# A change to a kernel

A Trainium2 kernel in raw Bass. Each change is traced through the code before it is run; then its result is given, and at the end why.

## The inputs

From the reference program:

~~~python
D_MODEL = 1024
BATCH = 1
SEQ = 512
DEPTH = 2
DEC_BATCH = 8
DEC_SEQ = 1
PAST_LEN = 4096
PAGE_SIZE = 128
N_META = 16
CHUNK = 128
RET_HEADS = 4
RET_DK = 256
RET_DV = 512
RET_QK = RET_HEADS * RET_DK
RET_V = RET_HEADS * RET_DV
ROPE_BASE = 10000.0
RW_HEADS = 16
RW_N = 64
RW_C = RW_HEADS * RW_N
LORA_W = 64
LORA_A = 64
LORA_V = 32
LORA_G = 128
RWKV_IN = 3 * RW_C + LORA_W + LORA_A + LORA_G
C_IN = 2 * RET_QK + 2 * RET_V + RWKV_IN + 2 * D_MODEL
D_FF = ((8 * D_MODEL + 3 * 256 - 1) // (3 * 256)) * 256
NORM_EPS = 1e-6
LNX_EPS = 64e-5
kernel_name = 'retnet_rwkv7_parallel_hybrid_step'
_drawn_inputs = setup_inputs
def setup_inputs(seed: int = 0) -> dict:
    key = jax.random.key(seed)
    ks = jax.random.split(key, 32)
    f32 = jnp.float32
    def nrm(k, shape, scale):
        return jax.random.normal(k, shape, f32) * scale
    return {
        'x_prompt': nrm(ks[0], (BATCH, SEQ, D_MODEL), 1.0),
        'x_sample': nrm(ks[1], (DEC_BATCH, DEC_SEQ, D_MODEL), 1.0),
        'state_ret': nrm(ks[2], (DEPTH, DEC_BATCH, RET_HEADS, RET_DK, RET_DV), 0.3),
        'state_wkv': nrm(ks[3], (DEPTH, DEC_BATCH, RW_HEADS, RW_N, RW_N), 0.5),
        'state_shift': nrm(ks[4], (DEPTH, DEC_BATCH, RWKV_IN), 1.0),
        'meta_tokens': nrm(ks[5], (N_META, D_MODEL), 1.0),
        'norm_gain': 1.0 + nrm(ks[6], (DEPTH, 4, D_MODEL), 0.05),
        'w_in': nrm(ks[7], (DEPTH, D_MODEL, C_IN), D_MODEL ** -0.5),
        'w_ret_out': nrm(ks[8], (DEPTH, RET_V, D_MODEL), RET_V ** -0.5),
        'w_rwkv_out': nrm(ks[9], (DEPTH, RW_C, D_MODEL), RW_C ** -0.5),
        'w_out': nrm(ks[10], (DEPTH, D_MODEL, D_MODEL), D_MODEL ** -0.5),
        'rwkv_mu': jax.random.uniform(ks[11], (DEPTH, RWKV_IN), f32),
        'rwkv_w0': -2.0 + nrm(ks[12], (DEPTH, RW_C), 1.0),
        'rwkv_w2': nrm(ks[13], (DEPTH, LORA_W, RW_C), 0.5 * LORA_W ** -0.5),
        'rwkv_a0': nrm(ks[14], (DEPTH, RW_C), 0.1),
        'rwkv_a2': nrm(ks[15], (DEPTH, LORA_A, RW_C), 0.5 * LORA_A ** -0.5),
        'rwkv_g2': nrm(ks[16], (DEPTH, LORA_G, RW_C), LORA_G ** -0.5),
        'rwkv_kk': 0.85 + nrm(ks[17], (DEPTH, RW_C), 0.05),
        'rwkv_ka': 1.0 + nrm(ks[18], (DEPTH, RW_C), 0.05),
        'rwkv_rk': nrm(ks[19], (DEPTH, RW_C), 0.1),
        'rwkv_lnx_w': 1.0 + nrm(ks[20], (DEPTH, RW_C), 0.05),
        'rwkv_lnx_b': nrm(ks[21], (DEPTH, RW_C), 0.02),
        'rwkv_v0': 1.0 + nrm(ks[22], (DEPTH - 1, RW_C), 0.1),
        'rwkv_v1': nrm(ks[23], (DEPTH - 1, RW_C, LORA_V), RW_C ** -0.5),
        'rwkv_v2': nrm(ks[24], (DEPTH - 1, LORA_V, RW_C), 0.5 * LORA_V ** -0.5),
        'ffn_w1': nrm(ks[25], (DEPTH, D_MODEL, D_FF), D_MODEL ** -0.5),
        'ffn_w3': nrm(ks[26], (DEPTH, D_MODEL, D_FF), D_MODEL ** -0.5),
        'ffn_w2': nrm(ks[27], (DEPTH, D_FF, D_MODEL), D_FF ** -0.5),
    }
def setup_inputs(seed=0):
    import zlib
    import numpy as np
    out = dict(_drawn_inputs(seed))
    spreads = {}
    factors = {'rwkv_lnx_b': 3.514}
    for name, (base, spread) in spreads.items():
        noise = np.random.default_rng([zlib.crc32(name.encode()), seed]).standard_normal(out[name].shape)
        drawn = base * np.exp(spread * noise) if base else spread * noise
        out[name] = jnp.asarray(drawn.astype(out[name].dtype))
    for name, factor in factors.items():
        out[name] = (out[name] * factor).astype(out[name].dtype)
    return out
~~~

## The kernel

This version passes the check below. Parts that the changes do not touch are left out, as marked.

~~~python
import math
import numpy as np
import concourse.bass as bass
from concourse import mybir
F32 = mybir.dt.float32
F32R = mybir.dt.float32r
ALU = mybir.AluOpType
ACT = mybir.ActivationFunctionType
P = 128
DEPTH, D_MODEL, SEQ, N_META, NB = 2, 1024, 512, 16, 8
KT = D_MODEL // P
TP = SEQ + N_META
T = TP + NB
HALF = T // 2
NC = 5
L = 2 * math.ceil(TP / NC / 2)
CH = [(c * L, min(L, TP - c * L)) for c in range(NC)]
HB = TP // 2
RH, DK, DV = 4, 256, 512
WH, WN = 16, 64
# ... lines 21 to 27 left out
TAB = {}
# ... lines 29 to 33 left out
    TAB[_n] = (_at, _w)
    _at += _w
NTAB = _at
# ... lines 37 to 85 left out
class Count:
    def __init__(self, known):
        self.known = known
        self.per = dict(known.get("per", {}))
        self.now, self.sems, self.new = {}, {}, {}
    def add(self, name, event, by=1):
        self.now[name] = self.now.get(name, 0) + by
        assert event not in self.new, event
        self.new[event] = (name, self.now[name])
        return self.sems[name], by
    def after(self, *event):
        name, value = self.known.get(event, (next(iter(self.sems)), 1))
        return self.sems[name], value
# ... lines 99 to 102 left out
def program(nc, d, known):
    C = Count(known)
# ... lines 105 to 114 left out
        C.sems[n] = nc.alloc_semaphore(n)
# ... lines 116 to 137 left out
    arena = sb("arena", 6 * KT * T)
# ... lines 139 to 142 left out
    tab = sb("tab", NTAB)
    par = sb("par", NPAR)
    lora = sb("lora", 4 * 1024 + KT * 32)
    low = sb("low", 2 * T)
    gd = sb("gd", T)
    rows = sb("rows", 3 * KT * NC + KT * NB)
    ps = nc.alloc_psum_tensor("ps", [P, 8, 512], F32)[:]
    def tb(name, rows_=P):
        a, w = TAB[name]
        return tab[0:rows_, a:a + w]
# ... lines 153 to 190 left out
    r_, k_, v_, w_, a_, kk_ = six
    tmp = [cut(yy, i * 540, 540) for i in range(7)]
# ... lines 193 to 195 left out
    mats = {}
    for n in ("X", "D", "AT", "DT", "Gak", "Grb", "Grk"):
        mats[n] = cut(xx, at, 8, L, rows_=L); at += 8 * L
# ... lines 199 to 225 left out
    def slot(name):
        return slots.get(name, 0)
# ... lines 228 to 232 left out
    def tensor_engine(pe):
        with pe.Fori(0, DEPTH) as l:
            state = {"tile": 0, "use": 0}
            order = []
            def take(name):
                n = state["use"]
                state["use"] += 1
                order.append(name)
                new_slots[name] = n % 4
                if n >= 4:
                    pe.wait_ge(*C.after("free", order[n - 4]))
                return n % 4
            def mm(phase, ins, *event):
                ins.then_inc(*C.add(f"pe_{phase}", event))
                C.new["tiles before", event] = state["tile"]
            def dense(phase, name, rhs, kt, ready=None):
                s = take(name)
                high, low_ = rhs
                for i in range(kt):
# ... lines 252 to 256 left out
                    if t % GROUP == 0:
                        pe.wait_ge(*C.after("w low", g))
# ... lines 259 to 268 left out
                    C.new["tiles before", ("mm", name)] = state["tile"]
# ... lines 270 to 292 left out
            for h in range(RH):
# ... lines 294 to 296 left out
                for c2 in range((NC + 1) // 2):
                    s = take(("vt", h, c2))
                    for c in range(min(2, NC - 2 * c2)):
                        c0, n = CH[2 * c2 + c]
# ... lines 301 to 304 left out
                for c4 in range(2):
                    s = take(("kt", h, c4))
                    for c in range(4 * c4, min(4 * c4 + 4, NC)):
                        for i in range(2):
                            a = (c % 2) * DK + i * P
                            c0, n = CH[c]
# ... lines 311 to 335 left out
                def query(b):
                    s = new_slots["so", h, b]
                    pe.wait_ge(*C.after("state", h, b))
                    for i in range(4):
                        for j in range(2):
                            ins = pe.matmul(ps[:, 2 * s, i:i + 1], st[b % 4][:, j, i * P:(i + 1) * P],
                                            q[:, j, TP + b:TP + b + 1], start=(j == 0), stop=(j == 1))
                    mm("ret", ins, "sample out", h, b)
# ... lines 344 to 350 left out
                for i in range(4):
                    s = take(("pv", h, i))
                    for j in range(NC):
                        if i == 0:
                            pe.wait_ge(*C.after("scores", h, j))
                        for half in range(2):
# ... lines 357 to 359 left out
                            n = CH[j][1]
# ... lines 361 to 363 left out
                    mm("ret", ins, "mm", ("pv", h, i))
# ... lines 365 to 367 left out
                s = take(("st", h))
                pe.wait_ge(*C.after("k rows", h))
                for i in range(2):
                    for c in range(NC):
                        n = CH[c][1]
                        ins = pe.matmul(ps[:, 2 * s + i, :], k_tok[0:n, c, i * P:(i + 1) * P], v_tok[0:n, c, :],
                                        start=(c == 0), stop=(c == NC - 1))
                mm("ret", ins, "mm", ("st", h))
                pe.wait_ge(*C.after("o square sum", h, 3))
                small("ret", ("on", h), [tb("mean_v")], [o_sq[:, 0, :]])
            for b in range(KT // 2):
                dense("mix", ("gw", b), xp, KT)
            for b in range(KT):
                dense("mix", ("gr", b), xp, KT)
                dense("mix", ("ro", b), split_o, 16, (lambda i: ("o low", i)) if b == 0 else None)
            for b in range(KT // 2, KT):
                dense("mix", ("gw", b), xp, KT)
            for b in range(2):
                dense("wkv", ("rw", 24 + b), xp, KT)
            for b in range(KT):
                dense("wkv", ("rw", 16 + b), xp, KT)
            pe.wait_ge(*C.after("lora in"))
            dense("wkv", ("rw", 8), xp, KT)
            pe.wait_ge(*C.after("shifted", 23))
            v1 = cut(lora, 4096, KT, 32)
            small("wkv", "v1", [v1[:, i, :] for i in range(KT)], [v_[:, i, :] for i in range(KT)], 32)
            def rest(b):
                dense("wkv", ("rw", b), xp, KT)
                if b == 0:
# ... lines 397 to 415 stand in the diff
                    pe.wait_ge(*C.after("s kk", b))
                    mm("scan", pe.matmul(ps[:, 2 * s, :], tb("blk"), cut(yy, 2 * W1, W1), start=True, stop=True),
                       "mm", ("sk", b))
                if x_ == 3:
                    s = take(("sv", b))
                    pe.wait_ge(*C.after("v diag", b))
                    mm("scan", pe.matmul(ps[:, 2 * s, :], tb("blk"), cut(yy, 3 * W1, W1), start=True, stop=True),
                       "mm", ("sv", b))
                if x_ == 5:
                    s = take(("sy", b))
                    pe.wait_ge(*C.after("ws new", b))
                    for hp in range(KT):
                        for e in range(2):
                            lo = slice(e * WN, (e + 1) * WN)
# ... lines 430 to 456 stand in the diff
                            i = 4 * half + j
                            ins = pe.matmul(ps[0:n, 2 * s, j * n:(j + 1) * n], mats[lhs][0:n, i, 0:n],
                                            mats[rhs][0:n, i, 0:n], start=True, stop=True)
                        mm("scan", ins, "mm", (name, u, half))
                    def turned(lv, half):
                        pe.wait_ge(*C.after("DT", u, half, lv))
                        s = take((f"D{lv}", u, half))
                        for j in range(4):
                            ins = pe.transpose(ps[0:n, 2 * s, j * n:(j + 1) * n], mats["DT"][0:n, 4 * half + j, 0:n],
# ... lines 466 to 475 stand in the diff
                        fill.pop(0)()
                        turned(lv, 1)
                        for half in range(2):
                            pe.wait_ge(*C.after("D", u, half, lv))
                            four(f"X{lv}", "AT", "D", half)
                        for half in range(2):
                            pe.wait_ge(*C.after("X", u, half, lv))
                            four(f"T{lv}", "X", "DT", half)
                        if 2 * c + o < NB:
                            sample_step(x_, 2 * c + o)
                    s = take(("C", u))
                    pe.wait_ge(*C.after("s mid", u))
                    for j in range(4):
                        pe.matmul(ps[0:n, 2 * s, j * P:(j + 1) * P], kk_[:, 4 * o + j, cs],
                                  s_mid[:, j].rearrange("p a b -> p (a b)"), start=True, stop=False)
                        for e in range(2):
                            hs = slice(e * WN, (e + 1) * WN)
                            ins = pe.matmul(ps[0:n, 2 * s, j * P + e * WN:j * P + (e + 1) * WN],
                                            mats["Gak"][0:n, 4 * e + j, 0:n], toks["Vt"][0:n, j, hs],
                                            start=False, stop=(e == 1))
                    mm("scan", ins, "mm", ("C", u))
                    sy = take(("Y", u))
                    for j in range(4):
                        pe.matmul(ps[:, 2 * sy, j * n:(j + 1) * n], s_mid[:, j].rearrange("p a b -> p (a b)"),
                                  r_[:, 4 * o + j, cs], start=(j == 0), stop=False, skip_group_check=True)
                    def add_y(lhs, m, last):
                        for j in range(4):
                            for e in range(2):
                                hs = slice(e * WN, (e + 1) * WN)
                                ins = pe.matmul(ps[hs, 2 * sy, j * n:(j + 1) * n], lhs(j, e, hs),
                                                mats[m][0:n, 4 * e + j, 0:n], start=False,
                                                stop=(last and j == 3), skip_group_check=True)
                        return ins
                    add_y(lambda j, e, hs: toks["Vt"][0:n, j, hs], "Grk", False)
                    pe.wait_ge(*C.after("C done", u))
                    pe.wait_ge(*C.after("DT", u, 1, 128))
                    s = take(("U", u))
                    for j in range(4):
                        for e in range(2):
                            i = 2 * j + e
                            ins = pe.matmul(ps[0:n, 2 * s, i * WN:(i + 1) * WN], mats["DT"][0:n, 4 * e + j, 0:n],
                                            c_tok[0:n, i, :], start=True, stop=True)
                    mm("scan", ins, "mm", ("U", u))
                    pe.wait_ge(*C.after("U done", u))
                    s = take(("S", u))
                    for j in range(4):
                        dst = ps[:, 2 * s, j * P:(j + 1) * P]
                        pe.matmul(dst, toks["Kt"][0:n, j, :], toks["Vt"][0:n, j, :], start=True, stop=False)
# ... lines 524 to 529 stand in the diff
            pe.wait_ge(*C.after("sy done", NB - 1))
            pe.wait_ge(*C.after("g low"))
            for b in range(-2, KT):
                if b + 2 < KT:
                    small("out", ("mu", b + 2), [tb("blk")], [r_[:, b + 2, :]])
                if 0 <= b + 1 < KT:
                    pe.wait_ge(*C.after("yc squared", b + 1))
                    small("out", ("va", b + 1), [tb("blk")], [k_[:, b + 1, :]])
                if b >= 0:
                    small("out", ("gg", b), [lora[:, 2048 + b * P:2048 + (b + 1) * P]], [low[:, T:2 * T]])
            for b in range(KT):
                dense("out", ("wo", b), split_r, KT, (lambda i: ("r low", i)) if b == 0 else None)
            for b in range(KT):
                dense("out", ("mo", b), split_y, KT, (lambda i: ("y low", i)) if b == 0 else None)
# ... lines 544 to 548 left out
            for b in range(KT):
                dense("ffn", ("f2", b), split_h, FK, (lambda i: ("hidden low", i)) if b == 0 else None)
# ... lines 551 to 553 left out
    def scalar_engine(act):
        with act.Fori(0, DEPTH) as l:
            def do(phase, ins, *event):
                ins.then_inc(*C.add(f"act_{phase}", event))
                act.wait_ge(*C.last(f"act_{phase}"))
            groups = {"next": 0}
            def split_weights(name):
                until = min(known.get(("tiles before", ("mm", name)), 0) // GROUP + 3, NGROUPS)
                for g in range(groups["next"], until):
                    n = g * GROUP // LOAD
                    if g * GROUP % LOAD == 0:
                        act.wait_ge(C.sems[f"w_full{n % 2}"], 16 * (n // 2 + 1))
                    if g >= 3:
                        act.wait_ge(*C.after("w used", g - 3))
                    a = g * GROUP % LOAD * P
                    act.activation(w_parts[:, g % 3, 0, :], ring[:, n % 2, a:a + GROUP * P], ACT.Copy).then_inc(
                        *C.add("act_split", ("w high", g)))
                    groups["next"] = g + 1
            def got(name):
                split_weights(name)
                act.wait_ge(*C.after("mm", name))
            def square(n, src, i):
                do("norm", act.activation(sq_at[n][:, i, :], src[:, i, :], ACT.Square), "squared", n, i)
            def high(phase, dst, src, *event):
                do(phase, act.activation(dst, src, ACT.Copy), *event)
# ... lines 579 to 582 left out
            def rsqrt(phase, buf, name, eps, scale=1.0):
                got(name)
                e = TAB["eps"][0] + eps
                do(phase, act.activation(wide(buf), bank2(name), ACT.Ln, bias=tab[:, e:e + 1], scale=scale), "free", name)
                do(phase, act.activation(buf, buf, ACT.Exp, scale=-0.5), "rsqrt", name)
# ... lines 588 to 592 left out
            for h in range(RH):
                for i in range(4):
                    got((f"v{i}", h))
                    if i == 0 and h:
                        act.wait_ge(*C.after("mm", ("on", h - 1)))
# ... lines 598 to 613 left out
                for c4 in range(2):
# ... lines 615 to 617 left out
                    for c in cl:
# ... lines 619 to 621 left out
                        do("ret", act.activation(k_tok[0:n, c, :], ps[0:n, 2 * s + (c % 4) // 2, a:a + DK], ACT.Copy,
                                                 scale=tab[0:n, kd:kd + 1]), "k row", h, c)
# ... lines 624 to 633 left out
                def sample_out(b):
                    act.wait_ge(*C.after("sample out", h, b))
# ... lines 636 to 669 left out
            for b in range(KT):
# ... lines 671 to 674 left out
                split_weights(("ro", b))
# ... lines 676 to 680 left out
            do("wkv", act.activation(tmp[0][:, 0:1], tab[:, TAB["id"][0]:TAB["id"][0] + 1], ACT.Copy, scale=0.0), "z0")
            do("wkv", act.activation(tmp[1][:, 0:1], tab[:, TAB["id"][0]:TAB["id"][0] + 1], ACT.Copy, scale=0.0), "z1")
            seen = []
            def raw(i):
# ... lines 685 to 689 left out
                do("wkv", act.activation(wide(tmp[n % 2][:, 1:T + 1]), bank2(("rw", i)), ACT.Copy), "free", ("rw", i))
                do("wkv", act.activation(sh_new[:, i, :], tmp[n % 2][:, TP:T + 1], ACT.Copy), "shift kept", i)
# ... lines 692 to 694 left out
            do("wkv", act.activation(low[0:64, 0:T], low[0:64, 0:T], ACT.Tanh), "tanh")
# ... lines 696 to 699 left out
            act.wait_ge(*C.after("low zero"))
            do("wkv", act.activation(wide(low[0:32, T:2 * T]), bank2("v1", 32), ACT.Copy), "v low")
            C.new["free", "v1"] = C.new["v low",]
            for b in range(KT):
                if b:
                    raw(8 + b)
                raw(b)
                got(("w", b))
                do("wkv", act.activation(wide(w_[:, b, :]), bank2(("w", b)), ACT.Sigmoid, bias=pr("w0", b)),
                   "free", ("w", b))
                got(("a", b))
                do("wkv", act.activation(wide(a_[:, b, :]), bank2(("a", b)), ACT.Sigmoid, bias=pr("a0", b)),
                   "free", ("a", b))
                got(("vm", b))
                if b:
                    act.wait_ge(*C.after("kk", b - 1))
                do("wkv", act.activation(wide(tmp[3][:, 0:T]), bank2(("vm", b)), ACT.Sigmoid, bias=pr("v0", b)),
                   "free", ("vm", b))
                if b == KT - 1:
# ... lines 719 to 735 stand in the diff
                    def token_rows(tok):
                        got((tok, u))
                        s = slot((tok, u))
                        do("scan", act.activation(toks[tok][0:n].rearrange("p a b -> p (a b)"), ps[0:n, 2 * s, :], ACT.Copy),
                           "free", (tok, u))
                    if u == (0, 0):
                        act.wait_ge(*C.after("scaled", KT - 1))
                    token_rows("Vt")
                    for lv in LEVELS:
                        for half in range(2):
                            name = (f"D{lv}", u, half)
                            got(name)
                            s = slot(name)
                            do("scan", act.activation(mats["D"][0:n, 4 * half:4 * half + 4, 0:n],
                                                      ps[0:n, 2 * s, 0:4 * n].rearrange("p (a b) -> p a b", b=n), ACT.Copy),
                               "D", u, half, lv)
                            C.new["free", name] = C.new["D", u, half, lv]
# ... lines 753 to 757 left out
                    s = slot(("C", u))
                    do("scan", act.activation(c_tok[0:n].rearrange("p a b -> p (a b)"), ps[0:n, 2 * s, :], ACT.Copy),
                       "C done", u)
                    C.new["free", ("C", u)] = C.new["C done", u]
                    got(("U", u))
                    s = slot(("U", u))
                    do("scan", act.activation(u_tok[0:n].rearrange("p a b -> p (a b)"), ps[0:n, 2 * s, :], ACT.Copy),
                       "U done", u)
                    C.new["free", ("U", u)] = C.new["U done", u]
                    got(("Y", u))
                    s = slot(("Y", u))
                    do("scan", act.activation(r_[:, 4 * o:4 * o + 4, c0:c0 + n],
                                              ps[:, 2 * s, 0:4 * n].rearrange("p (a b) -> p a b", b=n), ACT.Copy),
                       "Y done", u)
                    C.new["free", ("Y", u)] = C.new["Y done", u]
            def yc_square(b):
                act.wait_ge(*C.after("yc", b))
                do("out", act.activation(k_[:, b, :], r_[:, b, :], ACT.Square), "yc squared", b)
# ... lines 776 to 778 left out
            for b in range(-2, KT):
                if b + 2 < KT:
                    yc_square(b + 2)
                if 0 <= b + 1 < KT:
                    rsqrt("out", k_[:, b + 1, :], ("va", b + 1), 1, 1.0 / WN)
# ... lines 784 to 786 left out
            for b in range(KT):
                split_weights(("wo", b))
# ... lines 789 to 803 left out
            for b in range(FK):
# ... lines 805 to 808 left out
                if b >= 3:
                    act.wait_ge(*C.after("hidden low", b - 3))
# ... lines 811 to 820 left out
    def vector_engine(vec):
        with vec.Fori(0, DEPTH) as l:
            def do(phase, ins, *event):
                ins.then_inc(*C.add(f"vec_{phase}", event))
                vec.wait_ge(*C.last(f"vec_{phase}"))
            def got(name):
                vec.wait_ge(*C.after("mm", name))
            def mul(phase, out, a, b, *event):
                do(phase, vec.tensor_tensor(out, a, b, ALU.mult), *event)
# ... lines 830 to 837 left out
            def norm_add(n, src, gain):
                vec.wait_ge(*C.after("rsqrt", (n,)))
# ... lines 840 to 843 left out
            def norm_split(n, gain):
# ... lines 845 to 849 left out
                vec.wait_ge(*C.after("rsqrt", (n,)))
# ... lines 851 to 865 left out
            for h in range(RH):
# ... lines 867 to 927 left out
                vec.wait_ge(*C.after("rsqrt", ("on", h)))
# ... lines 929 to 932 left out
            for i in range(16):
                vec.wait_ge(*C.after("o high", i))
                low_part("mix", split_o, i, o_all[:, i, :], "o low", i)
# ... lines 936 to 938 left out
            for b in range(KT):
                vec.wait_ge(*C.after("free", ("gr", b)))
                got(("ro", b))
                mul("mix", wide(y[:, b, :]), bank2(("ro", b)), wide([rope_a, rope_b][b % 2]), "free", ("ro", b))
            seen = []
            vec.wait_ge(*C.after("shift in"))
            def shift(i, dst):
# ... lines 946 to 948 left out
                rw = tmp[n % 2]
                do("wkv", vec.tensor_tensor(tmp[2][:, 0:TP], rw[:, 0:TP], rw[:, 1:TP + 1], ALU.subtract), "diff", i)
                do("wkv", vec.tensor_tensor(tmp[2][:, TP:T], sh_in[:, i, :], rw[:, TP + 1:T + 1], ALU.subtract), "diff s", i)
                do("wkv", vec.scalar_tensor_tensor(dst, tmp[2][:, 0:T], pr("mu", i), rw[:, 1:T + 1], ALU.mult, ALU.add),
                   "shifted", i)
            shift(24, low[:, 0:T])
# ... lines 955 to 957 left out
            EM = math.exp(-0.5)
            for b in range(KT):
                shift(8 + b, k_[:, b, :])
                shift(b, r_[:, b, :])
                vec.wait_ge(*C.after("free", ("w", b)))
                do("wkv", vec.tensor_scalar(tmp[2][:, 0:T], w_[:, b, :], -EM, None, ALU.mult), "log decay", b)
                do("wkv", vec.tensor_tensor_scan(tmp[6][:, 0:NC * L], tb("keep"), tmp[2][:, 0:NC * L], 0.0, ALU.mult, ALU.add),
                   "summed", b)
                cum = tmp[6][:, 0:NC * L].rearrange("p (c t) -> p c t", t=L)
                r0 = b * 3 * NC
                do("wkv", vec.tensor_copy(rows[:, r0:r0 + NC], cum[:, :, L // 2]), "mid", b)
                do("wkv", vec.tensor_copy(rows[:, 3 * KT * NC + b * NB:3 * KT * NC + (b + 1) * NB], tmp[2][:, TP:T]),
                   "sample decay", b)
                do("wkv", vec.tensor_tensor(cum, cum, bc(rows[:, r0:r0 + NC], L), ALU.subtract), "from mid", b)
                do("wkv", vec.tensor_copy(rows[:, r0 + NC:r0 + 2 * NC], cum[:, :, L - 1]), "ends", b)
                do("wkv", vec.tensor_copy(rows[:, r0 + 2 * NC - 1:r0 + 2 * NC], tmp[6][:, TP - 1:TP]), "end", b)
                do("wkv", vec.tensor_tensor(w_[:, b, 0:TP], tmp[6][:, 0:TP], tmp[2][:, 0:TP], ALU.subtract), "e", b)
# ... lines 975 to 977 left out
                do("wkv", vec.tensor_tensor(tmp[4][:, 0:T], kk_[:, b, :], v_[:, b, :], ALU.subtract), "vf - v", b)
                mul("wkv", tmp[4][:, 0:T], tmp[4][:, 0:T], tmp[3][:, 0:T], "vf part", b)
                do("wkv", vec.tensor_tensor(v_[:, b, :], v_[:, b, :], tmp[4][:, 0:T], ALU.add), "v mixed", b)
                do("wkv", vec.tensor_scalar(kk_[:, b, :], k_[:, b, :], pr("kkw", b), None, ALU.mult), "kk raw", b)
                vec.wait_ge(*C.after("free", ("a", b)))
                do("wkv", vec.tensor_scalar(tmp[2][:, 0:T], a_[:, b, :], -1.0, pr("ka", b), ALU.add, ALU.mult), "a ka", b)
                do("wkv", vec.scalar_tensor_tensor(k_[:, b, :], tmp[2][:, 0:T], 1.0, k_[:, b, :], ALU.add, ALU.mult),
                   "k'", b)
                do("wkv", vec.scalar_tensor_tensor(tmp[4][:, 0:T], r_[:, b, :], pr("rk", b), k_[:, b, :], ALU.mult,
                                                   ALU.mult), "rkk", b)
                got(("kn", b))
                do("wkv", vec.tensor_scalar(wide(tmp[3][:, 0:T]), bank2(("kn", b)), 1e-24, None, ALU.max), "floor", b)
                C.new["free", ("kn", b)] = C.new["floor", b]
# ... lines 991 to 1000 stand in the diff
                mul("wkv", wide(w_[:, b, :]), bank2(("bo", b)), wide(v_[:, b, :]), "scaled", b)
                C.new["free", ("bo", b)] = C.new["scaled", b]
            def sample_step(x_, b):
                col = lambda src: bc(src[:, :, TP + b], WN)
                if x_ == 2:
                    got(("sk", b))
                    mul("scan", wt[2], ps[:, 2 * slot(("sk", b)), :].rearrange("p (a b) -> p a b", b=WN), col(a_),
                        "free", ("sk", b))
                if x_ == 3:
                    got(("sv", b))
                    mul("scan", wt[3], ps[:, 2 * slot(("sv", b)), :].rearrange("p (a b) -> p a b", b=WN), col(k_),
                        "free", ("sv", b))
                if x_ == 5:
                    got(("sy", b))
                    for e in range(2):
                        lo = slice(e * WN, (e + 1) * WN)
# ... lines 1017 to 1022 stand in the diff
            for c, (c0, n) in enumerate(CH):
# ... lines 1024 to 1029 stand in the diff
                        got(("Y", (0, 0)))
                    for e in range(2):
# ... lines 1032 to 1063 stand in the diff
                            C.new["free", (f"X{lv}", u, half)] = C.new["X", u, half, lv]
                        for half in range(2):
                            got((f"T{lv}", u, half))
                            do("scan", vec.tensor_tensor(m4("DT", half), m4("DT", half), b4(f"T{lv}", half), ALU.add),
                               "DT", u, half, 2 * lv)
                            C.new["free", (f"T{lv}", u, half)] = C.new["DT", u, half, 2 * lv]
                        if 2 * c + o < NB:
                            sample_step(x_, 2 * c + o)
                    got(("S", u))
                    s = slot(("S", u))
                    for e in range(2):
                        hs = slice(e * WN, (e + 1) * WN)
                        add = ps[hs, 2 * s, :].rearrange("p (a e b) -> p a e b", e=2, b=WN)[:, :, e, :]
                        do("scan", vec.tensor_tensor(s_wkv[hs, own, :], s_mid[hs, :, e, :], add, ALU.add), "s sum", u, e)
                    C.new["free", ("S", u)] = C.new["s sum", u, 1]
                    mul("scan", s_wkv[:, own, :], s_wkv[:, own, :], bc(rr[:, own, 1, c], WN), "s new", u)
            def centre(b):
                got(("mu", b))
                do("out", vec.scalar_tensor_tensor(wide(r_[:, b, :]), bank2(("mu", b)), -1.0 / WN, wide(r_[:, b, :]),
                                                   ALU.mult, ALU.add), "yc", b)
                C.new["free", ("mu", b)] = C.new["yc", b]
            def low_r(b):
                vec.wait_ge(*C.after("r high", b))
                low_part("out", split_r, b, r_[:, b, :], "r low", b)
            def low_y(b):
                vec.wait_ge(*C.after("y high", b))
                low_part("out", split_y, b, y[:, b, :], "y low", b)
            centre(0)
            centre(1)
            for b in range(KT):
                if b + 2 < KT:
                    centre(b + 2)
                vec.wait_ge(*C.after("rsqrt", ("va", b)))
                mul("out", r_[:, b, :], r_[:, b, :], k_[:, b, :], "yn", b)
                do("out", vec.tensor_scalar(r_[:, b, :], r_[:, b, :], pr("lnw", b), pr("lnb", b), ALU.mult, ALU.add), "ya", b)
                do("out", vec.tensor_tensor(r_[:, b, :], r_[:, b, :], w_[:, b, :], ALU.add), "yb", b)
                got(("gg", b))
                mul("out", wide(r_[:, b, :]), bank2(("gg", b)), wide(r_[:, b, :]), "y gated", b)
                C.new["free", ("gg", b)] = C.new["y gated", b]
# ... lines 1103 to 1107 left out
            for b in range(KT):
                got(("wo", b))
                mul("out", wide(gate_b[:, b, :]), bank2(("wo", b)), wide(gate_b[:, b, :]), "free", ("wo", b))
                do("out", vec.tensor_tensor(y[:, b, :], y[:, b, :], gate_b[:, b, :], ALU.add), "mixed in", b)
# ... lines 1112 to 1118 left out
            def low_h(b):
                vec.wait_ge(*C.after("hidden high", b))
                low_part("ffn", split_h, b, gtmp[b % 3], "hidden low", b)
# ... lines 1122 to 1135 left out
    def bcm(ap, n):
        return ap.unsqueeze(1).broadcast_to([ap.shape[0], n, ap.shape[1]])
    def sync_engine(sp):
        sp.dma_start(xx[:, 0:KT * T], d["x"]).then_inc(x_in, 16)
        sp.dma_start(tab, d["tab"]).then_inc(table_in, 16)
        with sp.Fori(0, DEPTH) as l:
            def dma(name, out, in_, *event):
                sp.dma_start(out, in_).then_inc(*C.add(name, event, 16))
# ... lines 1144 to 1152 left out
            for h in range(RH):
# ... lines 1154 to 1157 left out
                for b in range(NB):
# ... lines 1159 to 1161 left out
                    if b >= 1:
                        hb = h * NB + b + 3
                        if hb < RH * NB:
                            sp.wait_ge(*C.after("rst out", h, b - 1))
                            sp.wait_ge(*C.after("sample out", h, b - 1))
# ... lines 1167 to 1169 left out
                if (h + 1) * NB + 3 < RH * NB:
                    sp.wait_ge(*C.after("rst out", h, NB - 1))
                    sp.wait_ge(*C.after("sample out", h, NB - 1))
# ... lines 1173 to 1190 left out
            sp.wait_ge(*C.after("scaled", KT - 1))
# ... lines 1192 to 1195 left out
            for b in range(NB):
                sp.wait_ge(*C.after("ws new", b))
                dma(f"ws_out{b % 2}", d["nwkv_s"][bass.ds(l, 1), b].rearrange("a p k v -> p (a k) v"), ws[b % 2], "ws out", b)
                if b + 2 < NB:
                    sp.wait_ge(*C.after("ws out", b))
                    sp.wait_ge(*C.after("mm", ("sy", b)))
# ... lines 1202 to 1204 left out
            sp.wait_ge(*C.after("mm", ("sy", NB - 1)))
            sp.wait_ge(*C.after("sh out"))
            dma("y_back", yy, d["y_park"], "y back")
            sp.wait_ge(*C.after("s new", (NC - 1, 1)))
            dma("wp_out", d["nwkv_p"][bass.ds(l, 1)].rearrange("a p k v -> p (a k) v"), s_wkv, "wp out")
            sp.wait_ge(*C.after("wp out"))
            sp.wait_ge(*C.after("mm", ("Y", (NC - 1, 1))))
# ... lines 1212 to 1219 left out
    def pool_engine(pool):
        with pool.Fori(0, DEPTH) as l:
            def load(n):
                if n >= 2:
                    pool.wait_ge(*C.after("w low", (n - 1) * LOAD // GROUP - 1))
                pool.dma_start(ring[:, n % 2], d["w"][bass.ds(l * NLOADS + n, 1)].rearrange("a p n -> p (a n)")).then_inc(
                    C.sems[f"w_full{n % 2}"], 16)
            def sample(b):
                s_ = ws[b % 2]
                col = lambda src: bc(src[:, :, TP + b], WN)
                wrow = rows[:, 3 * KT * NC:].rearrange("p (k b) -> p k b", b=NB)[:, :, b]
                def do(out, a_op, b_op, op, *event):
                    pool.tensor_tensor(out, a_op, b_op, op).then_inc(*C.add("pool_scan", event))
                    pool.wait_ge(*C.last("pool_scan"))
                pool.wait_ge(*C.after("ws in", b))
                do(wt[0], s_, col(kk_), ALU.mult, "s kk", b)
                do(wt[1], bcm(tb("id2"), KT), col(v_), ALU.mult, "v diag", b)
                do(s_, s_, bc(wrow, WN), ALU.mult, "s w", b)
                pool.wait_ge(*C.after("free", ("sk", b)))
                do(s_, s_, wt[2], ALU.subtract, "s - skk b", b)
                pool.wait_ge(*C.after("free", ("sv", b)))
                do(s_, s_, wt[3], ALU.add, "ws new", b)
            after_scan = stream_order().index(("w_rwkv_out", 0, 0)) // GROUP
            load(0)
            for g in range(NGROUPS):
                n = g * GROUP // LOAD
                if g * GROUP % LOAD == 0 and n + 1 < NLOADS:
# ... lines 1247 to 1252 stand in the diff
                pool.wait_ge(*C.after("w high", g))
                pool.tensor_tensor(w_parts[:, g % 3, 1, :], ring[:, n % 2, a:a + GROUP * P], w_parts[:, g % 3, 0, :].bitcast(F32),
                                   ALU.subtract).then_inc(*C.add("pool_split", ("w low", g)))
            pool.wait_ge(arrived, len(go))
            nums = sorted(z.num for z in of_layer)
            assert nums == list(range(nums[0], nums[-1] + 1))
            pool.dma_reset(range(nums[0], nums[-1] + 1))
            pool.sem_clear(range(nums[0], nums[-1] + 1))
            for z in go.values():
                pool.sem_inc(z, 1)
    block = nc.Block()
    with block as bk:
        bk.tensor(tensor_engine)
        bk.scalar(scalar_engine)
        bk.vector(vector_engine)
        bk.gpsimd(pool_engine)
        bk.sync(sync_engine)
    return {**C.result(), "slots": new_slots}
def tables():
    t = np.zeros((P, NTAB), np.float32)
    def put(name, a):
        o, w = TAB[name]
        t[:a.shape[0], o:o + w] = a
    i = np.arange(P)
    same = (i[:, None] // WN == i[None, :] // WN)
# ... lines 1278 to 1280 left out
    put("id", np.eye(P))
    put("id2", np.concatenate([np.eye(WN)] * 2))
    put("row8", (i[:, None] % 32 == np.arange(NB)[None, :]) * 1.0)
    a, b = np.arange(L)[:, None], np.arange(L)[None, :]
    put("strict_st", (a < b) * 1.0)
    put("incl_st", (a <= b) * 1.0)
# ... lines 1287 to 1289 left out
    put("one_st", level(1).T)
# ... lines 1291 to 1293 left out
    pos = np.concatenate([np.arange(TP), np.full(NB, 4096)]).astype(np.float32)
# ... lines 1295 to 1300 left out
    put("kdec", (g[None, :, None] ** (TP - 1 - np.arange(NC)[None, None, :] * L - m)).reshape(L, RH * NC))
    rel = np.arange(TP)[None, None, :] - np.arange(L)[None, :, None]
    dec = np.where(rel >= 0, g[:, None, None] ** np.maximum(rel, 0), 0.0).astype(np.float32)
    return t, dec
def kernel(**inputs):
    import concourse.bacc as bacc
    from concourse.bass_utils import run_bass_kernel_spmd
    I = {n: np.asarray(a) for n, a in inputs.items()}
# ... lines 1309 to 1338 left out
    tab, dec = tables()
# ... lines 1340 to 1355 left out
    got = {n: np.asarray(r[f"out_{n}"]) for n in outs}
# ... lines 1357 to 1365 left out
~~~

## The check

Each version is built for the chip and then run in the instruction-level simulator with its race detector on. The run must end, and the outputs must be finite and agree with the reference within bounds. A version can fail by a data race, a semaphore race, a deadlock, NaN or inf, wrong values, a read of memory that it has not written, or a refusal by the build. The simulator fills memory that was never written with NaN and refuses most reads of bytes that still belong to an earlier tile. The race detector takes semaphore waits and drains, with what follows from them, as order. Queue order serves between TensorE's matmuls and transposes, except in the row-tile case below; on another engine it does not order a compute instruction's write after an earlier compute instruction's read, whatever the distance. It also counts as data races, when nothing orders them, two engines on one PSUM bank and 32-partition quadrant, reads included; two matmuls from different row tiles of one tiling mode into one bank and quadrant; and two Pool instructions in which different Q7 cores both read or both write the same 16 partitions, the cores being counted from each operand's start partition. A wait on an engine's compute instruction covers its earlier compute instructions. Most reads of SBUF or PSUM bytes last written under another tensor's name are refused, padding included.

## Change 1, to the kernel above

~~~diff
--- before.py
+++ after.py
@@ -397,19 +397,22 @@
                     pe.wait_ge(*C.after("tanh"))
                 small("wkv", ("w", b), [lora[:, b * P:(b + 1) * P]], [low[:, 0:T]])
                 small("wkv", ("a", b), [lora[:, 1024 + b * P:1024 + (b + 1) * P]], [low[:, 0:T]])
-                if b == 0:
-                    pe.wait_ge(*C.after("v low"))
+            def v_gate(b):
                 small("wkv", ("vm", b), [lora[:, 3072 + b * P:3072 + (b + 1) * P]], [low[:, T:2 * T]])
             rest(0)
+            pe.wait_ge(*C.after("v low"))
+            v_gate(0)
             for b in range(KT):
                 if b + 1 < KT:
                     dense("wkv", ("rw", 9 + b), xp, KT)
                 pe.wait_ge(*C.after("kk squared", b))
                 small("wkv", ("kn", b), [tb("blk")], [tmp[3][:, 0:T]])
+                if b + 1 < KT:
+                    rest(b + 1)
                 pe.wait_ge(*C.after("rkk", b))
                 small("wkv", ("bo", b), [tb("blk")], [tmp[4][:, 0:T]])
                 if b + 1 < KT:
-                    rest(b + 1)
+                    v_gate(b + 1)
             def sample_step(x_, b):
                 if x_ == 2:
                     s = take(("sk", b))
@@ -430,27 +433,29 @@
                             ins = pe.matmul(ps[lo, 2 * s + e, hp:hp + 1], ws[b % 2][lo, hp, :],
                                             r_[lo, hp, TP + b:TP + b + 1], start=True, stop=True)
                     mm("scan", ins, "mm", ("sy", b))
+            def grams(u, name, src, half, pairs):
+                (c0, n), o = CH[u[0]], u[1]
+                cs, hs = slice(c0, c0 + n), slice(half * WN, (half + 1) * WN)
+                s = take((name, u, half, pairs[0]))
+                rk = arena[hs, 0:6 * KT * T].rearrange("p (a k t) -> p a k t", a=6, t=T)
+                for m, j in enumerate(pairs):
+                    ins = pe.matmul(ps[0:n, 2 * s + m // 2, (m % 2) * 2 * n:(m % 2 + 1) * 2 * n],
+                                    src[hs, 4 * o + j, cs], rk[:, 0:6:5, 4 * o + j, cs], start=True, stop=True)
+                mm("scan", ins, "mm", (name, u, half, pairs[0]))
+            def first_grams(u):
+                if u[0] == 0:
+                    pe.wait_ge(*C.after("scaled", 4 * u[1] + 3))
+                grams(u, "B", a_, 0, (0, 1, 2, 3))
+            first_grams((0, 0))
             for c, (c0, n) in enumerate(CH):
                 cs = slice(c0, c0 + n)
                 for o in range(2):
                     u = (c, o)
-                    if c == 0:
-                        pe.wait_ge(*C.after("scaled", 4 * o + 3))
-                    def head(i):
-                        return slice((i // 4) * WN, (i // 4 + 1) * WN)
                     def token_rows(src, tok):
                         s = take((tok, u))
                         for j in range(4):
                             ins = pe.transpose(ps[0:n, 2 * s, j * P:(j + 1) * P], src[:, 4 * o + j, cs], tb("id"))
                         mm("scan", ins, "mm", (tok, u))
-                    def grams(name, src, half, pairs):
-                        s = take((name, u, half, pairs[0]))
-                        for m, j in enumerate(pairs):
-                            rk = arena[head(4 * half), 0:6 * KT * T].rearrange("p (a k t) -> p a k t", a=6, t=T)
-                            ins = pe.matmul(ps[0:n, 2 * s + m // 2, (m % 2) * 2 * n:(m % 2 + 1) * 2 * n],
-                                            src[head(4 * half), 4 * o + j, cs], rk[:, 0:6:5, 4 * o + j, cs],
-                                            start=True, stop=True)
-                        mm("scan", ins, "mm", (name, u, half, pairs[0]))
                     def four(name, lhs, rhs, half):
                         s = take((name, u, half))
                         for j in range(4):
@@ -466,10 +471,9 @@
                                                tab[0:n, TAB["id"][0]:TAB["id"][0] + n])
                         mm("scan", ins, "mm", (f"D{lv}", u, half))
                     token_rows(v_, "Vt")
-                    grams("B", a_, 0, (0, 1, 2, 3))
-                    grams("B", a_, 1, (0, 1, 2, 3))
-                    fill = [lambda: grams("K", k_, 0, (0, 1)), lambda: grams("K", k_, 0, (2, 3)),
-                            lambda: grams("K", k_, 1, (0, 1)), lambda: grams("K", k_, 1, (2, 3)),
+                    grams(u, "B", a_, 1, (0, 1, 2, 3))
+                    fill = [lambda: grams(u, "K", k_, 0, (0, 1)), lambda: grams(u, "K", k_, 0, (2, 3)),
+                            lambda: grams(u, "K", k_, 1, (0, 1)), lambda: grams(u, "K", k_, 1, (2, 3)),
                             lambda: token_rows(a_, "Bt"), lambda: token_rows(k_, "Kt")]
                     for x_, lv in enumerate(LEVELS):
                         turned(lv, 0)
@@ -524,6 +528,8 @@
                         ins = pe.matmul(dst, toks["Bt"][0:n, j, :],
                                         u_tok[0:n, 2 * j:2 * j + 2, :].rearrange("p a b -> p (a b)"), start=False, stop=True)
                     mm("scan", ins, "mm", ("S", u))
+                    if u != (NC - 1, 1):
+                        first_grams((c, 1) if o == 0 else (c + 1, 0))
                     ins = add_y(lambda j, e, hs: u_tok[0:n, 2 * j + e, :], "Grb", True)
                     mm("scan", ins, "mm", ("Y", u))
             pe.wait_ge(*C.after("Y done", (NC - 1, 1)))
@@ -719,17 +725,17 @@
                     do("wkv", act.activation(low[:, T:2 * T], gd, ACT.Sigmoid), "g low")
                 act.wait_ge(*C.after("kk raw", b))
                 do("wkv", act.activation(tmp[3][:, 0:T], kk_[:, b, :], ACT.Square), "kk squared", b)
+                split_weights(("kn", b))
+                act.wait_ge(*C.after("floor", b))
+                do("wkv", act.activation(tmp[3][:, 0:T], tmp[3][:, 0:T], ACT.Ln), "log of kk", b)
+                do("wkv", act.activation(tmp[3][:, 0:T], tmp[3][:, 0:T], ACT.Exp, scale=-0.5), "rsqrt", ("kn", b))
+                do("wkv", act.activation(w_[:, b, 0:TP], w_[:, b, 0:TP], ACT.Exp), "exp e'", b)
                 do("wkv", act.activation(tmp[5][:, 0:TP], tmp[6][:, 0:TP], ACT.Exp), "exp e", b)
                 do("wkv", act.activation(tmp[6][:, 0:TP], tmp[6][:, 0:TP], ACT.Exp, scale=-1.0), "exp -e", b)
-                do("wkv", act.activation(w_[:, b, 0:TP], w_[:, b, 0:TP], ACT.Exp), "exp e'", b)
                 rw = rows[:, b * 3 * NC:b * 3 * NC + 2 * NC]
                 do("wkv", act.activation(rw, rw, ACT.Exp), "rows", b)
                 wr = rows[:, 3 * KT * NC + b * NB:3 * KT * NC + (b + 1) * NB]
                 do("wkv", act.activation(wr, wr, ACT.Exp), "sample rows", b)
-                split_weights(("kn", b))
-                act.wait_ge(*C.after("floor", b))
-                do("wkv", act.activation(tmp[3][:, 0:T], tmp[3][:, 0:T], ACT.Ln), "log of kk", b)
-                do("wkv", act.activation(tmp[3][:, 0:T], tmp[3][:, 0:T], ACT.Exp, scale=-0.5), "rsqrt", ("kn", b))
             for c, (c0, n) in enumerate(CH):
                 for o in range(2):
                     u = (c, o)
@@ -991,10 +997,12 @@
                 vec.wait_ge(*C.after("rsqrt", ("kn", b)))
                 mul("wkv", kk_[:, b, :], kk_[:, b, :], tmp[3][:, 0:T], "kk", b)
                 mul("wkv", a_[:, b, :], a_[:, b, :], kk_[:, b, :], "b", b)
-                vec.wait_ge(*C.after("sample rows", b))
+                vec.wait_ge(*C.after("exp e'", b))
                 do("wkv", vec.scalar_tensor_tensor(kk_[:, b, 0:TP], kk_[:, b, 0:TP], -1.0, w_[:, b, 0:TP], ALU.mult,
                                                    ALU.mult), "kn", b)
+                vec.wait_ge(*C.after("exp e", b))
                 mul("wkv", r_[:, b, 0:TP], r_[:, b, 0:TP], tmp[5][:, 0:TP], "r scaled", b)
+                vec.wait_ge(*C.after("exp -e", b))
                 mul("wkv", k_[:, b, 0:TP], k_[:, b, 0:TP], tmp[6][:, 0:TP], "k scaled", b)
                 mul("wkv", a_[:, b, 0:TP], a_[:, b, 0:TP], tmp[6][:, 0:TP], "b scaled", b)
                 got(("bo", b))
@@ -1017,6 +1025,7 @@
                         do("scan", vec.tensor_copy(r_[lo, :, TP + b], ps[lo, 2 * slot(("sy", b)) + e, 0:KT]),
                            "sy done" if e else "sy half done", b)
                     C.new["free", ("sy", b)] = C.new["sy done", b]
+            vec.wait_ge(*C.after("rows", KT - 1))
             do("scan", vec.memset(s_wkv, 0.0), "s zero")
             do("scan", vec.memset(s_mid, 0.0), "s mid zero")
             rr = rows[:, 0:3 * KT * NC].rearrange("p (k n c) -> p k n c", n=3, c=NC)
@@ -1024,6 +1033,28 @@
                 for o in range(2):
                     u = (c, o)
                     own = slice(4 * o, 4 * o + 4)
+                    def m4(m, half):
+                        return mats[m][0:n, 4 * half:4 * half + 4, 0:n]
+                    def b4(name, half):
+                        return ps[0:n, 2 * slot((name, u, half)), 0:4 * n].rearrange("p (a b) -> p a b", b=n)
+                    def mask_(m, k=4):
+                        return bcm(tb(m, n)[:, 0:n], k)
+                    def gram_masks(name, half, pairs, m, which):
+                        key = (name, u, half, pairs[0])
+                        got(key)
+                        s = slot(key)
+                        for bk in range(len(pairs) // 2):
+                            src = ps[0:n, 2 * s + bk, 0:4 * n].rearrange("p (a t b) -> p a t b", a=2, t=2)[:, :, which, :]
+                            j = 4 * half + pairs[0] + 2 * bk
+                            do("scan", vec.tensor_tensor(mats[m][0:n, j:j + 2, 0:n], src,
+                                                         mask_(("incl_st", "strict_st")[which], 2), ALU.mult),
+                               m, u, half, pairs[0] + 2 * bk)
+                            C.new["free", key] = C.new[m, u, half, pairs[0] + 2 * bk]
+                    idl = bcm(tab[0:n, TAB["id"][0]:TAB["id"][0] + n], 4)
+                    for half in range(2):
+                        gram_masks("B", half, (0, 1, 2, 3), "AT", 1)
+                        mul("scan", m4("DT", half), m4("AT", half), mask_("one_st"), "DT1", u, half)
+                        do("scan", vec.tensor_tensor(m4("DT", half), m4("DT", half), idl, ALU.add), "DT", u, half, 2)
                     if c:
                         got(("Y", (c - 1, 1) if o == 0 else (c, 0)))
                     elif o:
@@ -1032,32 +1063,12 @@
                         hs = slice(e * WN, (e + 1) * WN)
                         mul("scan", s_mid[hs, :, e, :], s_wkv[hs, own, :], bc(rr[hs, own, 0, c], WN),
                             "s mid" if e else "s mid half", u)
-                    def m4(m, half):
-                        return mats[m][0:n, 4 * half:4 * half + 4, 0:n]
-                    def b4(name, half):
-                        return ps[0:n, 2 * slot((name, u, half)), 0:4 * n].rearrange("p (a b) -> p a b", b=n)
-                    def mask_(m, k=4):
-                        return bcm(tb(m, n)[:, 0:n], k)
-                    def gram_masks(name, half, pairs, first, second):
-                        key = (name, u, half, pairs[0])
-                        got(key)
-                        s = slot(key)
-                        banks = len(pairs) // 2
-                        for t, (m, w) in enumerate(((first, "incl_st"), (second, "strict_st"))):
-                            for bk in range(banks):
-                                src = ps[0:n, 2 * s + bk, 0:4 * n].rearrange("p (a t b) -> p a t b", a=2, t=2)[:, :, t, :]
-                                j = 4 * half + pairs[0] + 2 * bk
-                                do("scan", vec.tensor_tensor(mats[m][0:n, j:j + 2, 0:n], src, mask_(w, 2), ALU.mult),
-                                   m, u, half, pairs[0] + 2 * bk)
-                        C.new["free", key] = C.new[second, u, half, pairs[-2]]
-                    idl = bcm(tab[0:n, TAB["id"][0]:TAB["id"][0] + n], 4)
                     for half in range(2):
-                        gram_masks("B", half, (0, 1, 2, 3), "Grb", "AT")
-                        mul("scan", m4("DT", half), m4("AT", half), mask_("one_st"), "DT1", u, half)
-                        do("scan", vec.tensor_tensor(m4("DT", half), m4("DT", half), idl, ALU.add), "DT", u, half, 2)
+                        gram_masks("B", half, (0, 1, 2, 3), "Grb", 0)
                     for x_, lv in enumerate(LEVELS):
                         if x_ < 4:
-                            gram_masks("K", x_ // 2, ((0, 1), (2, 3))[x_ % 2], "Grk", "Gak")
+                            gram_masks("K", x_ // 2, ((0, 1), (2, 3))[x_ % 2], "Grk", 0)
+                            gram_masks("K", x_ // 2, ((0, 1), (2, 3))[x_ % 2], "Gak", 1)
                         for half in range(2):
                             got((f"X{lv}", u, half))
                             mul("scan", m4("X", half), b4(f"X{lv}", half), mask_(f"lv{lv}"), "X", u, half, lv)
@@ -1247,6 +1258,7 @@
                     load(n + 1)
                 if g == after_scan:
                     pool.wait_ge(*C.after("scaled", KT - 1))
+                    pool.wait_ge(*C.after("sample rows", KT - 1))
                     for b in range(NB):
                         sample(b)
                 a = g * GROUP % LOAD * P
~~~

### Trace

1. The diff, in order.
- PE, projections: `("vm", b)` leaves `rest` and becomes `v_gate`. `rest(b + 1)` moves before `("bo", b)`. This touches PSUM slots, `tmp[3]`, `tmp[4]` and `low`.
- PE, scan: `grams` takes `u`. `first_grams(u)` issues the half-0 B products early, after `("S", prev)` and before the last `add_y`. The old `scaled` wait moves inside it.
- ACT: the Ln/Exp of `tmp[3]` moves first, and `exp e'` goes ahead of `exp e` and `exp -e`. `rows` and `sample rows` come last.
- Vector, projections: one wait on `sample rows` becomes waits on `exp e'`, `exp e` and `exp -e`. `rows` of KT-1 is awaited before the scan.
- Vector, scan: AT and DT are made before the `got(("Y", ...))` wait, and Grb after `s mid`. `gram_masks` handles one mask per call.
- Pool: adds a wait on `sample rows` of KT-1.

2. Slot order in the projections, middle trip b=3. Takes run `a3, bo2, vm3, rw12, kn3, rw4, w4, a4, bo3, vm4, rw13`. Each waits for the one four places back: kn3 on a3, rw4 on bo2 ("scaled" 2), w4 on vm3, a4 on rw12, bo3 on kn3 ("floor" 3), vm4 on rw4, rw13 on w4. Could a4 waiting on rw12 close a cycle? rw12 is freed by ACT `raw(12)` in trip 4. ACT ends trip 3 with only `floor` 3 needed, which needs kn3, issued earlier. `raw` reuses two buffers, and the Vector shifts of trip 3 come ahead of `floor` 3. Vector's `got(("bo", 3))` then needs PE past a4, which needs nothing from "scaled" 3. No cycle.

3. First and last trips. `rest(0)`, the `v low` wait, then vm0 is the old sequence. At b=7 the order ends `bo6, vm7, kn7, bo7`, so B0 of (0,0) waits on bo6, Vt on vm7, B1 on kn7. All are freed by ACT or Vector without the scan.

4. Weight stream. Is rw4 starved, now that bo3 stands behind it? The dense order stays rw12, rw4, rw13, so the stream matches. ACT has split for rw4 by `split_weights(("kn", 3))` in trip 3, reached without bo3. Pool halts at `after_scan` for "scaled" 7. The relative dense order up to that group is unchanged, and the new wait needs only ACT's tail of trip 7, which follows `floor` 7. It terminates.

5. Buffers in the projections. `tmp[4]` is read by bo b; Vector rewrites it in b+1 only after `got(("bo", b))`. `tmp[3]` is read by kn b; `floor` follows `got(("kn", b))`, and ACT's next sigmoid into it waits for `kk` b. `low[:, T:2*T]` is overwritten as "g low" at b=7 after `got(("vm", b))`, and vm7 is its last gate read. These hold.

6. Narrower Vector waits. The "kn" product reads `w_` after `exp e'`. "r scaled" reads `tmp[5]` after `exp e`. "k scaled" and "b scaled" read `tmp[6]` after `exp -e`, which also covers the earlier `exp e` read on ACT. In b+1, Vector's scan overwrites `tmp[6]` after that same wait. ACT's next write to `tmp[5]` follows `kk raw` b+1, hence "r scaled" b.

7. Can `rows` be touched too soon? ACT's exponential for b covers columns 15b to 15b+9, plus its eight sample columns; Vector's writes for b+1 start at 15(b+1) and at the next sample group. They are disjoint. Scan reads of `rr[..., 0, c]` and `rr[..., 1, c]` come after `vec.wait_ge(*C.after("rows", KT - 1))`, covering all earlier ACT blocks. Pool reads `wrow` after its own `sample rows` wait. The sync queue's DMAs into `yy` after "scaled" 7 meet no pending ACT use, since only `rows` remains.

8. Early B product, operands. For (0,0) the wait is "scaled" 3, blocks 0 to 3; for (0,1) "scaled" 7, issued inside (0,0) after S. It reads `a_`, `r_` and `kk_` of the next chunk or other block half. ACT's "Y done" writes `r_` only in the current unit's columns and blocks, and sample results go to columns TP+b. No overlap. Vt of (0,0) also follows the "scaled" 3 wait.

9. Early B product, PSUM. Order is `C, Y, U, S, B0', Vt', B1', D', K'`. B0' waits on C's release ("C done"), so it lands in C's two banks, not the open Y bank. Its start flag therefore clears no Y bits; the Trainium skill's PSUM page confines that clearing to the output's bank. Width is 2·2·106 = 424 fp32 per bank, below 512. The change of tiling mode into that bank, from 128 rows to 64 at the same start partition, is separated by ACT's read. Vt' waits on Y: its last `add_y` is issued before that take.

10. K' waits on B0' free. `C.new["free", key]` is set by the AT pass and then overwritten by the Grb pass, so the recorded count is the later one. Vector reaches Grb after `got(("Y", prev))`, whose matmuls precede Vt'. The X tile two takes after K' waits for B1' free, also from the Grb pass ahead of the levels. No deadlock and no bank reused under the Grb read. The K tile behaves likewise: Gak follows Grk and wins.

11. Suspicion: AT and DT of the next unit are written before Y of the current one is known complete. Who still reads them? AT is read in `four(f"X{lv}", "AT", ...)` and DT in transposes, T products and U. All precede S on PE, and Vector's previous iteration has `got(("S", u))`. The TensorE page states matmuls complete in program order, so those reads are over. The still-pending `add_y` reads `mats["Grb"]` and `u_tok`. Grb is rewritten only after `got(("Y", ...))`, which exists for every unit except the first (`if c` / `elif o`). `s_mid` keeps the same wait.

12. First unit: AT goes into `xx`, which dense products read as `xp`. `got(("bo", 7))` and `got` of B0 follow every `rw` product. Last unit: `u != (NC - 1, 1)` skips the extra product, so each B0 is issued once, with n=104 at c=4. Event names such as `("Grb", u, half, 0)` and `2` remain unique, so the assertion in `add` stays quiet. The lambdas in `fill` are popped in their own iteration.

13. The left-out lines around `raw`, the vm consumer and the Bt/Kt rows are unchanged, and nothing printed makes them fail. The riskiest new access is the early overwrite of AT and DT, closed by `got(("S", u))`. Next is the late Grb read of the B banks, closed by the overwritten free event. The forecast is that the check is met.

Verdict before the run: it passes the check (chance of passing: 91 in 100).

### Result

The version passed the check.

## Why change 1 passed

A near version failed with a data race:

~~~text
RaceCondition: Single-core race (core 0)
READ(rows_63) without proper synchronization with prior op WRITE(rows_63) which is Activation instruction #566, but this READ is only synchronized with Activation instructions through #564.
Prior Instruction I-15681 : ACT Activation wait:S[act_wkv]>=144 out=[dt.float32@rows_63_set+176:[[184, 128], [1, 8]]] in=[dt.float32@rows_63_set+176:[[184, 128], [1, 8]], 0, 1, 0] func=ActivationFunctionType.Exp  update:S[act_wkv]++1
[cut]
~~~

From that version to this one:

~~~diff
--- before.py
+++ after.py
@@ -1026,4 +1026,5 @@
                            "sy done" if e else "sy half done", b)
                     C.new["free", ("sy", b)] = C.new["sy done", b]
+            vec.wait_ge(*C.after("rows", KT - 1))
             do("scan", vec.memset(s_wkv, 0.0), "s zero")
             do("scan", vec.memset(s_mid, 0.0), "s mid zero")
@@ -1258,4 +1259,5 @@
                 if g == after_scan:
                     pool.wait_ge(*C.after("scaled", KT - 1))
+                    pool.wait_ge(*C.after("sample rows", KT - 1))
                     for b in range(NB):
                         sample(b)
~~~

In the projections, the riskiest edge is the one to ACT's row exponentials. The passing kernel ran `"sample rows"` before the `kk` rsqrt, and Vector's `vec.wait_ge(*C.after("sample rows", b))` stood ahead of `"scaled"`. Any engine that waited for `"scaled"` therefore inherited it.

Now the ACT order is `"exp e'"`, `"exp e"`, `"exp -e"`, `"rows"`, `"sample rows"`, and Vector waits no further than `"exp -e"`. Pool's `"scaled"` wait misses the last two.

`rows` is 3·8·5 + 8·8 = 184 wide. The message's write at +176 with 8 columns is 120 + 7·8, so it is `"sample rows"` of b = 7. Instruction #566 against order through #564 fits `"exp -e"`. The message cuts off the reader. It is likely Pool's `wrow` in `"s w"`, since Vector's `rr` covers only columns 0 to 119. `pool.wait_ge(*C.after("sample rows", KT - 1))` closes it.

The added Vector wait orders `rr`. With that wait alone removed: not run.

In the scan, early AT and DT are held by `got(("S", u))`, and Grb by the `Y` wait. The rule comes from the check's statement and the message: a read of what another engine's compute instruction wrote needs a wait or a drain, with what follows from them, that reaches the write itself or a later compute instruction of that engine.

On a chip. No chip run of this version is shown, and a pass in the simulator leaves that open.

The trace in hindsight. The forecast was right. Step 7 decided it: it put the `rows` reads behind the Vector wait and `wrow` behind Pool's own wait, which are the lines whose absence the near version shows. Steps 9 to 11 closed the early B product, the shared release of its tile and the early AT and DT writes, and their slot order recounts correctly. Steps 7 and 13 rest partly on left-out lines, for the `yy` transfers and for `raw`. The run settles that the reordered takes neither deadlock nor race in the simulator.

To carry over. When a combined wait is split into earlier, narrower ones, list every write on that engine behind the new wait points and find each reader on other engines that had been ordered only through the old wait.
